# A change to a kernel

A Trainium2 kernel in raw Bass. Each change is traced through the code before it is run; then its result is given, and at the end why.

## The inputs

From the reference program:

~~~python
D_MODEL = 1024
BATCH = 1
SEQ = 256
DEPTH = 2
DEC_BATCH = 8
DEC_SEQ = 8
PAST_LEN = 2048
PAGE_SIZE = 128
BRANCH_WIDTH = D_MODEL // 2
N_BRANCH = 3
LRU_WIDTH = BRANCH_WIDTH
LRU_BLOCKS = 8
LRU_BLOCK = LRU_WIDTH // LRU_BLOCKS
CONV_WIDTH = 4
LRU_C = 8.0
MLA_HEADS = 8
QK_NOPE = 64
QK_ROPE = 32
QK_HEAD = QK_NOPE + QK_ROPE
V_HEAD = BRANCH_WIDTH // MLA_HEADS
Q_LORA = D_MODEL // 4
KV_LORA = D_MODEL // 4
ROPE_THETA = 10000.0
Q_BLOCK = 128
ATTN_SCALE = QK_HEAD ** -0.5
CHUNK = 128
SGU_WIDTH = BRANCH_WIDTH
SGU_GROUPS = 4
SGU_GROUP_DIM = SGU_WIDTH // SGU_GROUPS
D_FF = ((8 * D_MODEL + 3 * 256 - 1) // (3 * 256)) * 256
EPS = 1e-6
NEG_INF = -1e30
OFF_CQ = LRU_WIDTH
OFF_CKV = OFF_CQ + Q_LORA
OFF_KPE = OFF_CKV + KV_LORA
OFF_U = OFF_KPE + QK_ROPE
OFF_V = OFF_U + SGU_WIDTH
OFF_G = OFF_V + SGU_WIDTH
IN_WIDTH = OFF_G + N_BRANCH * D_MODEL
kernel_name = 'hybrid_rglru_mla_chunkmlp_decode_step'
~~~

The reference program's inputs, by name, type and shape:

~~~text
x_prompt: float32 [1, 256, 1024]
x_sample: float32 [8, 8, 1024]
cache_kv_latent: float32 [2, 160, 128, 256]
cache_k_rope: float32 [2, 160, 128, 32]
page_table: int32 [8, 16]
state_rglru_h: float32 [2, 8, 512]
state_rglru_conv: float32 [2, 8, 3, 512]
attn_norm: float32 [2, 1024]
w_in: float32 [2, 1024, 5152]
conv_w: float32 [2, 4, 512]
conv_b: float32 [2, 512]
lru_gate_a_w: float32 [2, 8, 64, 64]
lru_gate_a_b: float32 [2, 8, 64]
lru_gate_x_w: float32 [2, 8, 64, 64]
lru_gate_x_b: float32 [2, 8, 64]
lru_lambda: float32 [2, 512]
q_a_norm: float32 [2, 256]
w_uq: float32 [2, 256, 768]
kv_a_norm: float32 [2, 256]
w_ukv: float32 [2, 256, 1024]
q_nope_norm: float32 [2, 64]
q_rope_norm: float32 [2, 32]
k_nope_norm: float32 [2, 64]
k_rope_norm: float32 [2, 32]
sgu_ln_g: float32 [2, 512]
sgu_ln_b: float32 [2, 512]
sgu_w: float32 [2, 4, 128, 128]
sgu_b: float32 [2, 4, 128]
w_branch: float32 [2, 3, 512, 1024]
w_out: float32 [2, 1024, 1024]
ffn_norm: float32 [2, 1024]
w_gate: float32 [2, 1024, 2816]
w_up: float32 [2, 1024, 2816]
w_down: float32 [2, 2816, 1024]
~~~

## The kernel

This version passes the check below. Parts that the changes do not touch are left out, as marked.

~~~python
from contextlib import ExitStack
import numpy as np
import concourse.bass as bass
from concourse import mybir
DEPTH, D, SEQ, NB, NT = 2, 1024, 256, 8, 8
TS = NB * NT
T = SEQ + TS
KT = D // 128
H, DN, DR, DV = 8, 64, 32, 64
HT = H * NT
KVL = 256
PAGE, NPG, PAST, NPHYS = 128, 16, 2048, 160
# ... lines 13 to 21 left out
GELU_C = float(np.sqrt(2.0 / np.pi))
# ... lines 23 to 31 left out
    at, n = {}, 0
    for name, width in parts:
        at[name] = (n, n + width)
        n += width
    return at, n
VEC, NVEC = _columns((("attn_g", 8), ("ffn_g", 8), ("conv_w", 16), ("conv_b", 4), ("ba", 4), ("bx", 4),
                      ("lam", 4), ("qa_g", 2), ("kva_g", 2), ("qn_g", 1), ("kn_g", 1), ("qr_g", 1),
# ... lines 39 to 45 stand in the diff
    ctx = ExitStack()
    def sb(name, shape, dt=f32, on=None):
        return (on or ctx).enter_context(nc.sbuf_tensor(name, shape, dt))
# ... lines 49 to 53 left out
    ones = sb("ones", [128, 128])
    vec = sb("vec", [128, NVEC])
    rb = sb("rb", [128, T])
    small = sb("small", [128, 48])
    hlast = sb("hlast", [128, 4, 1 + NB])
    convn = sb("convn", [128, 4, 1 + NB, 3])
# ... lines 60 to 66 stand in the diff
    va = sb("va", [128, 4, T], on=st1)
    ua = sb("ua", [128, 4, T], on=st1)
    xpp = sb("xpp", [128, 4, 3 + SEQ], on=st1)
# ... lines 70 to 72 left out
    ti = sb("ti", [128, 4, T], on=st1)
    mu = sb("mu", [128, 4, T], on=st1)
    st1.close()
    y1_hi, y1_lo = sb("y1_hi", [128, 4, T], f32r), sb("y1_lo", [128, 4, T], f32r)
    st = ExitStack()
    comb_hi = sb("comb_hi", [128, 2, 2, 320], f32r, on=st)
    comb_lo = sb("comb_lo", [128, 2, 2, 320], f32r, on=st)
    qabs = sb("qabs", [128, 2, NB, HT], on=st)
    q128 = sb("q128", [128, NB, HT], f32r, on=st)
    latnew = sb("latnew", [TS, KVL + 2], on=st)
# ... lines 83 to 91 stand in the diff
    kpe = sb("kpe", [128, T], on=st2)
    lat = sb("lat", [128, 2, T], on=st2)
# ... lines 94 to 96 left out
    st3 = ExitStack()
    tmp8 = sb("tmp8", [128, KT, T], on=st3)
# ... lines 99 to 102 left out
    ge = sb("ge", [128, 4, T], on=st3)
# ... lines 104 to 108 left out
    ident_r = sb("ident_r", [128, 128], f32r, on=under_wkT)
    mask_r = sb("mask_r", [128, 384], f32r, on=under_wkT)
# ... lines 111 to 119 left out
    vp = sb("vp", [128, 2, H * DV], on=st3)
# ... lines 121 to 134 left out
    tpage = sb("tpage", [128, TBUF, CHUNK, 384], on=st4)
# ... lines 136 to 156 left out
    PS = ctx.enter_context(nc.psum_tensor("PS", [128, 8, 512], f32))
    eps_t = small[:, 47:48]
    def cst(name):
        return const[:, CONST[name][0]:CONST[name][1]]
    def v(name, i=0, n=1):
        return vec[:, VEC[name][0] + i:VEC[name][0] + i + n]
    def f(t):
        return t.bitcast(f32)
    S_E, S_S, S_Q, S_P, S_SP4, S_NSP4, S_HBA, S_HBX, S_GQK, S_HLN = 0, 4, 8, 12, 16, 20, 24, 28, 32, 36
    def sm(c, i=0, n=1):
        return small[:, c + i:c + i + n]
    waits_passed = ctx.enter_context(nc.semaphore("waits_passed"))
    class Signal:
        def __init__(self, name, per_layer, credit=0):
            self.sem = ctx.enter_context(nc.semaphore(name))
            self.per_layer, self.credit = per_layer, credit
        def at(self, l, n):
            return l * self.per_layer + (n + self.credit)
    x_moved = [Signal(f"x_moved{i}", 0) for i in range(2)]
    consts_in = Signal("tables_loaded", 0)
    consts_set = Signal("consts_set", 0)
# ... lines 178 to 184 stand in the diff
    unit_done = Signal("unit_done", UNITS, credit=SLOTS)
    bank_free = [Signal(f"bank_free{b}", BANK_USES[b], credit=1) for b in range(8)]
# ... lines 187 to 199 left out
    uq_copied = Signal("uq_copied", 6)
# ... lines 201 to 216 left out
    lru_h = Signal("lru_scanned", 1)
    y0h = Signal("y0_hi_ready", 1)
    y0_ready = Signal("y0_ready", 1)
    gsq = Signal("gelu_square", 2)
    garg = Signal("gelu_argument", 2)
    gth = Signal("gelu_tanh", 2)
# ... lines 223 to 225 left out
    varsq = Signal("sgu_square", 1)
    var_mm = Signal("sgu_var_sum", 1)
    sgu_rs = Signal("sgu_rs", 1)
    sgu_scaled = Signal("sgu_scaled", 1)
    vln = Signal("sgu_v_ready", 1)
    vT_mm = Signal("sgu_transposed", 3)
    vT = Signal("sgu_v_copied", 3)
    sgu_w = Signal("sgu_weights_masked", 1)
    sgu_mm = Signal("sgu_done", 4)
# ... lines 235 to 241 stand in the diff
    qpe_ready = Signal("query_rotary_ready", 1)
    q_zeroed = Signal("query_rows_zeroed", 1)
# ... lines 244 to 246 left out
    kT_copied = Signal("key_copied", 4)
    kstat = Signal("key_sums", 1)
    krs = Signal("key_rs", 1)
    kT_ready = Signal("key_ready", 1)
    vp_mm = Signal("value_done", 2)
    vp_ready = Signal("value_ready", 2)
    abs_mm = Signal("absorbed_done", 1)
    abs_ready = Signal("absorbed_ready", 1)
# ... lines 255 to 312 left out
    out_sent = Signal("outputs_sent", 16 * 5)
# ... lines 314 to 323 left out
    class Banks:
# ... lines 325 to 329 left out
        def take(self, l, b):
            n = self.last(l, b)
            self.inside[b] += 1
            return n
# ... lines 334 to 343 left out
    banks = Banks()
    block = ctx.enter_context(nc.Block())
    @block.sync
    def _(sp):
# ... lines 348 to 364 left out
        def load_tpages(l, b, c, of):
            at = of[CHUNK * c:CHUNK * c + CHUNK]
            if not (isinstance(b, int) and b == 0 and c < TBUF):
                sp.wait_ge(pt_lo.sem, pt_lo.at(l, b * NCH + (c + 1 - TBUF)))
                sp.wait_ge(pt_rope.sem, pt_rope.at(l, b * NCH + (c + 1 - TBUF)))
# ... lines 370 to 373 left out
        def load_rows(l, q, m, of):
            at = of[2 * m:2 * m + 2]
            if not (isinstance(q, int) and q == 0 and m < 4):
                sp.wait_ge(rows_split.sem, rows_split.at(l, q * (NPG // 2) + (m - 3)))
# ... lines 378 to 392 left out
        def weights(l, u):
            sp.wait_ge(lo_done.sem, l * UNITS + (u - SLOTS + 1))
            sp.dma_start(raw[:, u % SLOTS, :], ins["stream"][bass.ds(l * UNITS + u, 1)].rearrange(
                "o p n -> p (o n)")).then_inc(raw_in[u % SLOTS].sem, 16)
        def layer(l, groups):
            stream(l, 0, 6)
# ... lines 399 to 404 stand in the diff
            sp.wait_ge(sgu_y.sem, sgu_y.at(l, 1))
            sequence(l, 1)
            sp.wait_ge(p_free.sem, p_free.at(l, 1))
# ... lines 408 to 410 left out
            with sp.Fori(0, (NB - 4) // 2) as i:
# ... lines 412 to 448 left out
        sp.wait_ge(out_sent.sem, DEPTH * out_sent.per_layer)
    @block.gpsimd
    def _(pool):
        nc.gpsimd.memset(ones[:], 1.0).then_inc(consts_set.sem, 1)
        with pool.Fori(0, DEPTH) as l:
            pool.wait_ge(h_ready.sem, h_ready.at(l, 0))
            pool.sem_inc(waits_passed, 1)
            pool.dma_start(vec[:], ins["vecs"][bass.ds(l, 1)].rearrange("o p n -> p (o n)")).then_inc(vec_in.sem, 16)
            pool.wait_ge(unit_done.sem, unit_done.at(l, 0))
            pool.sem_inc(waits_passed, 1)
            pool.wait_ge(h_ready.sem, h_ready.at(l, 1))
            pool.sem_inc(waits_passed, 1)
# ... lines 461 to 466 left out
            pool.sem_inc(waits_passed, 1)
            nc.gpsimd.affine_select(out=wsp[:], in_=wsp[:], compare_op=ALU.is_ge, fill=0.0, base=0,
                                    pattern=[[0, 4], [1, 128]], channel_multiplier=-1)
            nc.gpsimd.affine_select(out=wss[:], in_=wss[:], compare_op=ALU.is_ge, fill=0.0, base=0,
                                             pattern=[[0, 4], [1, TS]], channel_multiplier=-1).then_inc(sgu_w.sem, 1)
            nc.gpsimd.memset(qpz[:], 0.0)
            def gelu_argument(n, src):
                pool.wait_ge(gsq.sem, gsq.at(l, n + 1))
                pool.sem_inc(waits_passed, 1)
                nc.gpsimd.tensor_scalar(ge[:], ge[:], 0.044715, 1.0, ALU.mult, ALU.add)
                pool.drain()
                nc.gpsimd.tensor_tensor(ge[:], ge[:], src[:], ALU.mult).then_inc(garg.sem, 1)
            gelu_argument(0, va)
            pool.wait_ge(attw_in.sem, attw_in.at(l, 32))
            pool.sem_inc(waits_passed, 1)
            pool.wait_ge(lru_gated.sem, lru_gated.at(l, 1))
            pool.sem_inc(waits_passed, 1)
# ... lines 484 to 489 stand in the diff
            pool.sem_inc(waits_passed, 1)
            pool.dma_start(outs["lat"][bass.ds(l, 1)].rearrange("o p k t -> p (o k) t"), lat[:]).then_inc(out_sent.sem, 16)
            pool.dma_start(outs["kpe"][bass.ds(l, 1)].rearrange("o p t -> p (o t)"), kpe[0:DR, :]).then_inc(out_sent.sem, 16)
            pool.wait_ge(uq_copied.sem, uq_copied.at(l, 6))
            pool.sem_inc(waits_passed, 1)
            nc.gpsimd.memset(qz[:], 0.0).then_inc(q_zeroed.sem, 1)
            pool.wait_ge(lru_h.sem, lru_h.at(l, 1))
# ... lines 497 to 502 stand in the diff
            pool.wait_ge(qpe_ready.sem, qpe_ready.at(l, 1))
            pool.sem_inc(waits_passed, 1)
            pool.drain()
# ... lines 506 to 515 stand in the diff
            pool.sem_inc(waits_passed, 1)
            pool.dma_start(outs["vrows"][bass.ds(l, 1)].rearrange("o p k t -> p (o k) t"), va[:, :, SEQ:T]).then_inc(out_sent.sem, 16)
            pool.wait_ge(sn_copied.sem, sn_copied.at(l, 1))
            pool.sem_inc(waits_passed, 1)
            pat = [[8, NB], [0, H], [1, NT]]
# ... lines 521 to 523 left out
            nc.gpsimd.affine_select(out=snew[:], in_=snew[:], compare_op=ALU.is_ge, fill=MASKED, base=0,
                                                pattern=[[-8, NB], [0, H], [0, NT]], channel_multiplier=1).then_inc(sn_ready.sem, 1)
            pool.wait_ge(abs_ready.sem, abs_ready.at(l, 1))
            pool.sem_inc(waits_passed, 1)
# ... lines 528 to 540 left out
            def rotary_lo(b, c):
                pool.wait_ge(pt_hi.sem, pt_hi.at(l, b * NCH + (c + 1)))
                pool.sem_inc(waits_passed, 1)
# ... lines 544 to 604 left out
    def _(pe):
        mm = nc.tensor.matmul
# ... lines 607 to 635 left out
        def grouped(out, lhsT, rhss):
            for n, r in enumerate(rhss):
                last = mm(out, lhsT, r, start=n == 0, stop=n == len(rhss) - 1)
            return last
        def project(l):
# ... lines 641 to 644 left out
            pe.wait_ge(bank_free[5].sem, banks.take(l, 5))
            pe.wait_ge(a_copied.sem, a_copied.at(l, 2))
            grouped(PS[:, 5, 0:T], ones[:], [tmp8[:, i, :] for i in (0, 1)]).then_inc(cstat.sem, 1)
# ... lines 648 to 651 left out
            pe.wait_ge(bank_free[6].sem, banks.take(l, 6))
            pe.wait_ge(a_copied.sem, a_copied.at(l, 8))
            grouped(PS[:, 6, 0:T], ones[:], [tmp8[:, i, :] for i in (2, 3)]).then_inc(cstat.sem, 1)
            pe.wait_ge(bank_free[7].sem, banks.take(l, 7))
            pe.wait_ge(a_copied.sem, a_copied.at(l, 9))
            pe.wait_ge(consts_in.sem, 32)
            mm(PS[:, 7, 0:T], cst("blk32"), tmp8[:, 4, :], start=True, stop=True).then_inc(cstat.sem, 1)
# ... lines 659 to 661 left out
            for j in range(4):
                pe.wait_ge(conv_done.sem, conv_done.at(l, j + 1))
                for g in range(2):
                    b = 4 + (2 * j + g) % 4
                    pe.wait_ge(bank_free[b].sem, banks.take(l, b))
                    mm(PS[:, b, 0:T], wgate[:, g, j, :], xc[:, j, :], start=True, stop=True).then_inc(lgate_mm.sem, 1)
            pe.wait_ge(clo.sem, clo.at(l, 1))
            for u, ms in ((13, ((0, 1), (1, 2), (2, 3), (3, 0))), (14, ((0, 1), (1, 2)))):
                pe.wait_ge(lo_done.sem, lo_done.at(l, u + 1))
                for m, b in ms:
                    pe.wait_ge(bank_free[b].sem, banks.take(l, b))
                    last = tiles(PS[:, b, 0:T], u % SLOTS, [(2 * m + k, cq_hi[:, k, :], cq_lo[:, k, :]) for k in range(2)])
                    last.then_inc((unit_done if m == len(ms) - 1 else uq_mm).sem, 1)
            pe.wait_ge(bank_free[4].sem, banks.take(l, 4))
# ... lines 676 to 700 stand in the diff
                pe.wait_ge(bank_free[b].sem, banks.take(l, b))
                c = slice(32 + 128 * (j % 2), 160 + 128 * (j % 2))
                n = 0
                for k in range(2):
                    for w, a in ((comb_hi, lat_hi), (comb_hi, lat_lo), (comb_lo, lat_hi)):
# ... lines 706 to 757 stand in the diff
            mm(PS[0:TS, 2, :], kpe[:, SEQ:T], qpz[:, :, SEQ:T], start=True, stop=False)
            for j in range(4):
# ... lines 760 to 765 stand in the diff
                pe.wait_ge(bank_free[4 + g].sem, banks.take(l, 4 + g))
                for c in range(2):
                    pe.wait_ge(vT.sem, vT.at(l, c + 1))
                    mm(PS[:, 4 + g, 128 * c:128 * c + 128], v_tokens[:, c, 128 * g:128 * g + 128], wsp[:, g, :], start=True, stop=True)
                pe.wait_ge(vT.sem, vT.at(l, 3))
                mm(PS[:, 4 + g, SEQ:T], v_tokens[0:TS, 2, 128 * g:128 * g + 128], wss[:, g, :], start=True, stop=True).then_inc(sgu_mm.sem, 1)
        def prompt_attention(l):
            def scores(h):
                b = h % 2
                pe.wait_ge(bank_free[b].sem, banks.take(l, b))
                mm(PS[:, b, 0:384], ident_r[:], mask_r[:], start=True, stop=False)
                for qt, c0, n in ((0, 0, 128), (1, 128, 256)):
                    t = slice(128 * qt, 128 * qt + 128)
                    mm(PS[:, b, c0:c0 + n], qz[:, h, t], kT[:, h // 2, 0:n], start=False, stop=False)
                    last = mm(PS[:, b, c0:c0 + n], qpz[:, h, t], kpe[:, 0:n], start=False, stop=qt == 1)
                last.then_inc(ps_mm.sem, 1)
            def values(h):
                ob = 4 + h // 2
                if h % 2 == 0:
                    pe.wait_ge(bank_free[ob].sem, banks.take(l, ob))
                pe.wait_ge(ps_pT.sem, ps_pT.at(l, h + 1))
                o = PS[64 * (h % 2):64 * (h % 2) + 64, ob, :]
                mm(o[:, 0:256], vp[:, 0, 64 * h:64 * h + 64], pT[:, h % 2, 0:256], start=True, stop=False)
# ... lines 789 to 795 stand in the diff
                    scores(h + 2)
                b = 2 + h % 2
                pe.wait_ge(ps_prob.sem, ps_prob.at(l, h + 1))
                pe.wait_ge(bank_free[b].sem, banks.take(l, b))
# ... lines 800 to 805 stand in the diff
        def rotary_bank(p, par):
# ... lines 807 to 831 left out
        def seq_max(l, b, par):
            pe.wait_ge(s_m1.sem, s_m1.at(l, b + 1))
            pe.sem_inc(waits_passed, 1)
            nc.tensor.transpose(PS[0:HT, 4 + par, 0:128], m1[:], cst("ident")).then_inc(s_m1T.sem, 1)
        def seq_spread(l, b, par):
            pe.wait_ge(s_diag.sem, s_diag.at(l, b + 1))
            pe.sem_inc(waits_passed, 1)
            mm(PS[:, 4 + par, 128:128 + HT], ones[0:HT, :], mx[:, 1:1 + HT], start=True, stop=True).then_inc(s_mb.sem, 1)
# ... lines 840 to 910 left out
        def pages_end_and_first_round(l):
# ... lines 912 to 946 left out
            pe.wait_ge(y0_ready.sem, y0_ready.at(l, 1))
# ... lines 948 to 953 stand in the diff
            pe.wait_ge(yvh.sem, yvh.at(l, 1))
            pe.wait_ge(y1_ready.sem, y1_ready.at(l, 1))
            pe.sem_inc(waits_passed, 1)
            for o in range(8, 12):
                branch(l, 0, o)
        y_tiles = [(y0_hi, y0_lo), (y1_hi, y1_lo), (y2_hi, y2_lo)]
# ... lines 960 to 962 left out
        def branch(l, r, o):
# ... lines 964 to 967 left out
            pe.wait_ge(bank_free[b].sem, banks.take(l, b))
# ... lines 969 to 976 left out
        def ffn(l):
# ... lines 978 to 984 left out
            def output_unit_ready(m):
                pe.wait_ge(lo_done.sem, lo_done.at(l, U_E + m + 1))
                pe.wait_ge(bank_free[m % 4].sem, banks.take(l, m % 4))
# ... lines 988 to 1049 left out
    def _(act):
        def A(out, in_, func, **kw):
            return nc.scalar.activation(out, in_, func, **kw)
        def release(b):
            act.drain().then_inc(bank_free[b].sem, 1)
        def split(l, c, i=0, step=0):
            u, s, filled = unit_at(c, i, step)
            act.wait_ge(raw_in[s].sem, raw_in[s].at(l, filled * 16 + 16))
            act.wait_ge(unit_done.sem, unit_done.at(l, u - SLOTS + 1))
            A(w_hi[:, s, :], raw[:, s, :], ACT.Copy).then_inc(hi_done.sem, 1)
        def rs(out, sums, width, scale=1.0):
# ... lines 1061 to 1077 left out
        def evac(l, u, bank, dst, sq):
            act.wait_ge(unit_done.sem, unit_done.at(l, u + 1))
            A(dst, PS[:, bank, 0:T], ACT.Copy)
            if sq is not None:
                A(sq, PS[:, bank, 0:T], ACT.Square)
            act.drain().then_inc(a_copied.sem, 1)
            release(bank)
        def log_mean(out, sums, width, scale=1.0):
            A(out, sums, ACT.Ln, scale=scale / width, bias=eps_t[0:out.shape[0], 0:1])
        def root(out):
            return A(out, out, ACT.Exp, scale=-0.5)
# ... lines 1089 to 1095 left out
        def project(l):
# ... lines 1097 to 1137 left out
            A(ge[:], va[:], ACT.Square).then_inc(gsq.sem, 1)
            act.wait_ge(params.sem, params.at(l, 1))
            for j in range(4):
                for g, dst, hb in ((0, tr, S_HBA), (1, ti, S_HBX)):
                    b = 4 + (2 * j + g) % 4
                    act.wait_ge(lgate_mm.sem, lgate_mm.at(l, 2 * j + g + 1))
                    A(dst[:, j, :], PS[:, b, 0:T], ACT.Tanh, scale=0.5, bias=sm(hb, j)).then_inc(lgate.sem, 1)
                    release(b)
            split(l, 15)
            for m, bank in ((0, 1), (1, 2), (2, 3), (3, 0)):
# ... lines 1148 to 1153 left out
                act.drain().then_inc(uq_copied.sem, 1)
                release(bank)
            split(l, 16)
            for m, bank in ((0, 1), (1, 2)):
# ... lines 1158 to 1162 left out
                A(tmp8[:, m, :], PS[:, bank, 0:T], ACT.Square)
                act.drain().then_inc(uq_copied.sem, 1)
                release(bank)
            act.wait_ge(garg.sem, garg.at(l, 1))
            A(ge[:], ge[:], ACT.Tanh, scale=GELU_C).then_inc(gth.sem, 1)
            for j in range(4):
                A(mu[:, j, :], tr[:, j, :], ACT.Tanh, scale=sm(S_SP4, j), bias=sm(S_SP4, j))
            for j in range(4):
                last = A(tr[:, j, :], tr[:, j, :], ACT.Exp, scale=sm(S_NSP4, j), bias=sm(S_NSP4, j))
# ... lines 1172 to 1208 stand in the diff
                A(kT[:, j, :], PS[:, b, 0:T], ACT.Copy)
# ... lines 1210 to 1233 stand in the diff
                last = A(q128[:, :, 32 * jt:32 * jt + 32].rearrange("p b (h t) -> p h b t", h=4),
# ... lines 1235 to 1250 stand in the diff
                act.wait_ge(ps_max.sem, ps_max.at(l, h + 1))
                A(sp_[:, s, 0:128], PS[:, h % 2, 0:128], ACT.Exp, scale=SCALE, bias=cols[:, 2:3], accum_out=cols[:, 4:5])
                A(sp_[:, s, 128:384], PS[:, h % 2, 128:384], ACT.Exp, scale=SCALE, bias=cols[:, 3:4], accum_out=cols[:, 5:6])
                act.drain().then_inc(ps_exp.sem, 1)
                release(h % 2)
            def pair_hi(j):
# ... lines 1257 to 1265 stand in the diff
                if h == 1:
                    act.wait_ge(qpz_ready.sem, qpz_ready.at(l, 1))
# ... lines 1268 to 1271 left out
                A(pT[:, h % 2, :], PS[:, 2 + h % 2, 0:384], ACT.Copy).then_inc(ps_pT.sem, 1)
                release(2 + h % 2)
# ... lines 1274 to 1279 left out
        def pages_hi(l, b, c):
            act.wait_ge(tpage_in[c % TBUF].sem, tpage_in[c % TBUF].at(l, tpages_all(b, c)))
            A(lt_hi[:, c % 2], tpage[:, c % TBUF], ACT.Copy).then_inc(pt_hi.sem, 1)
# ... lines 1283 to 1285 left out
        def seq_rs(l, b, par):
            act.drain()
            A(kss[:, par], kss[:, par], ACT.Exp, scale=-0.5).then_inc(s_rs.sem, 1)
        def page_rows_hi(l, q, m):
# ... lines 1290 to 1293 left out
            A(r_hi[:, at, 0:KVL], rrow[:, src, :], ACT.Copy).then_inc(rows_hi.sem, 1)
# ... lines 1295 to 1435 left out
    def _(dve):
        V = nc.vector
        def release(b):
            dve.drain().then_inc(bank_free[b].sem, 1)
        def split(l, c, i=0, step=0):
            u, s, _ = unit_at(c, i, step)
            dve.wait_ge(hi_done.sem, hi_done.at(l, u + 1))
            V.tensor_tensor(w_lo[:, s, :], raw[:, s, :], f(w_hi[:, s, :]), ALU.subtract).then_inc(lo_done.sem, 1)
        def lo(out, whole, hi_):
            return V.tensor_tensor(out, whole, f(hi_), ALU.subtract)
        def over(t, n, at=1):
            return t.rearrange("p (o t) -> p o t", o=1).to_broadcast([t.shape[0], n, t.shape[1]])
# ... lines 1448 to 1499 left out
        def project(l):
# ... lines 1501 to 1550 left out
            lo(lat_lo[:], lat[:], lat_hi[:]).then_inc(clo.sem, 1)
# ... lines 1552 to 1554 left out
            V.scalar_tensor_tensor(ti[:], ti[:], 1.0, xc[:], ALU.add, ALU.mult).then_inc(lru_gated.sem, 1)
# ... lines 1556 to 1559 left out
            V.tensor_tensor(rt[:, 1, :], PS[:, 4, 0:T], cst("sin"), ALU.mult)
            release(4)
            V.tensor_tensor(kpe[:], kpe[:], cst("cos"), ALU.mult)
            dve.drain()
            V.tensor_tensor(kpe[:], kpe[:], rt[:, 1, :], ALU.add).then_inc(kpe_ready.sem, 1)
            dve.wait_ge(gth.sem, gth.at(l, 1))
            V.scalar_tensor_tensor(va[:], ge[:], 1.0, va[:], ALU.add, ALU.mult).then_inc(gelu.sem, 1)
# ... lines 1567 to 1575 stand in the diff
            dve.wait_ge(qrs.sem, qrs.at(l, 1))
            dve.wait_ge(q_zeroed.sem, q_zeroed.at(l, 1))
            for r in range(2):
                rows = slice(64 * r, 64 * r + 64)
                last = V.scalar_tensor_tensor(qz[rows].rearrange("p (j r) t -> p r j t", r=2)[:, r], qn[rows], sm(S_GQK)[rows],
                                              tmp8[rows, 4:8, :], ALU.mult, ALU.mult)
# ... lines 1582 to 1589 left out
            first_m = mu[:, :, SEQ:T].rearrange("p j (b t) -> p j b t", b=NB)[:, :, :, 0]
# ... lines 1591 to 1595 left out
            for j in range(4):
                V.tensor_tensor_scan(ti[:, j, :], tr[:, j, :], ti[:, j, :], 0.0, ALU.mult, ALU.add)
            dve.drain()
# ... lines 1599 to 1616 stand in the diff
            V.tensor_tensor(tmp8[:, 2:4, :], PS[:, 4:6, 0:T], over(cst("sin"), 2), ALU.mult)
            release(4)
            release(5)
            V.tensor_tensor(qpe[:], qpe[:], over(cst("cos"), 2), ALU.mult)
            dve.drain()
# ... lines 1622 to 1627 stand in the diff
                for jt in range(2):
                    dst = q128[rows, :, 32 * jt:32 * jt + 32].rearrange("p b (h t) -> p h b t", h=4)
# ... lines 1630 to 1632 left out
            release(6)
        def spatial_sums(l):
            dve.wait_ge(sgu_mm.sem, sgu_mm.at(l, 4))
            dve.wait_ge(small_in.sem, small_in.at(l, 64))
            dve.wait_ge(out_sent.sem, out_sent.at(l, 80))
            V.tensor_tensor(va[:], PS[:, 4:8, 0:T], sbias[:], ALU.add)
            for b in range(4, 8):
                release(b)
        def spatial_gelu(l):
            dve.wait_ge(gth.sem, gth.at(l, 2))
            V.scalar_tensor_tensor(ua[:], ge[:], 1.0, ua[:], ALU.add, ALU.mult).then_inc(gelu.sem, 1)
        def spatial_gated(l):
            dve.drain()
            V.scalar_tensor_tensor(va[:], ua[:], 0.5, va[:], ALU.mult, ALU.mult).then_inc(sgu_y.sem, 1)
        def prompt_attention(l):
# ... lines 1648 to 1657 left out
            V.tensor_copy(snew[:].rearrange("p b (h t) -> p h b t", h=H),
                                       PS[0:TS, 2, :].rearrange("p (h b t) -> p h b t", h=H, b=NB)).then_inc(sn_copied.sem, 1)
            release(2)
            def normalised(h):
                s, cols = h % 3, pst[:, h % 3, :]
                dve.wait_ge(ps_exp.sem, ps_exp.at(l, h + 1))
                V.reciprocal(cols[:, 6:8], cols[:, 4:6])
                dve.drain()
# ... lines 1666 to 1674 stand in the diff
            spatial_gelu(l)
            normalised(3)
# ... lines 1677 to 1685 left out
            lo(y2_lo[:], va[:], y2_hi[:]).then_inc(y2_ready.sem, 1)
# ... lines 1687 to 1690 left out
        def pair_lo(l, j):
            dve.wait_ge(y1h.sem, y1h.at(l, j + 1))
            lo(y1_lo[:, j, 0:SEQ], PS[:, 4 + j, 0:SEQ], y1_hi[:, j, 0:SEQ]).then_inc(y1p.sem, 1)
# ... lines 1694 to 1723 left out
            V.tensor_scalar_mul(mx[:, 1:1 + HT], cst("ident")[0:HT, 0:HT], mx[:, 0:1]).then_inc(s_diag.sem, 1)
# ... lines 1725 to 1983 left out
def _layout(p):
    L = range(DEPTH)
    ukv = p["w_ukv"].reshape(DEPTH, 2, 128, H, DN + DV)
    lat = p["cache_kv_latent"].reshape(DEPTH * NPHYS, PAGE, KVL)
# ... lines 1988 to 1990 left out
    bias = p["sgu_b"]
# ... lines 1992 to 2009 left out
def kernel(**inputs):
# ... lines 2011 to 2015 left out
    ins = {k: nc.dram_tensor("in_" + k, list(a.shape), mybir.dt.from_np(a.dtype), kind="ExternalInput").ap() for k, a in arrays.items()}
# ... lines 2017 to 2023 left out
    y, lat, kpe, vr = rows(o["yT"]), rows(o["lat"]), np.swapaxes(o["kpe"], 1, 2), rows(o["vrows"])
# ... lines 2025 to 2031 left out
~~~

## The check

Each version is built for the chip and then run in the instruction-level simulator with its race detector on. The run must end, and the outputs must be finite and agree with the reference within bounds. A version can fail by a data race, a semaphore race, a deadlock, NaN or inf, wrong values, a read of memory that it has not written, or a refusal by the build. The simulator fills memory that was never written with NaN and refuses most reads of bytes that still belong to an earlier tile. The race detector takes semaphore waits and drains, with what follows from them, as order. Queue order serves between TensorE's matmuls and transposes, except in the row-tile case below; on another engine it does not order a compute instruction's write after an earlier compute instruction's read, whatever the distance. It also counts as data races, when nothing orders them, two engines on one PSUM bank and 32-partition quadrant, reads included; two matmuls from different row tiles of one tiling mode into one bank and quadrant; and two Pool instructions in which different Q7 cores both read or both write the same 16 partitions, the cores being counted from each operand's start partition. A wait on an engine's compute instruction covers its earlier compute instructions. Most reads of SBUF or PSUM bytes last written under another tensor's name are refused, padding included.

## Change 1, to the kernel above

~~~diff
--- before.py
+++ after.py
@@ -39,7 +39,7 @@
                       ("kr_g", 1), ("ln_g", 4), ("ln_b", 4), ("h0", 4 * NB), ("conv0", 4 * NB * 3)))
 CONST, NCONST = _columns((("ident", 128), ("blk64", 128), ("blk32", 128), ("rot", 128), ("sel", 512),
                           ("cos", T), ("sin", T), ("mask", 384), ("fold", 128)))
-BANK_USES = [36, 36, 35, 35, 12, 17, 17, 9]
+BANK_USES = [36, 36, 35, 34, 12, 17, 16, 9]
 def build_program(nc, ins, outs):
     f32, f32r, i32 = mybir.dt.float32, mybir.dt.float32r, mybir.dt.int32
     ALU, ACT, AX = mybir.AluOpType, mybir.ActivationFunctionType, mybir.AxisListType
@@ -60,7 +60,11 @@
     table = sb("table", [1, NB * NPG], i32)
     y0_hi, y0_lo = sb("y0_hi", [128, 4, T], f32r), sb("y0_lo", [128, 4, T], f32r)
     under_y2 = ExitStack()
+    under_tokens = ExitStack()
+    ksq = sb("ksq", [128, 4, T], on=under_tokens)
+    under_tokens.close()
     v_tokens = sb("v_tokens", [128, 3, 4 * 128], on=under_y2)
+    wv_first = sb("wv_first", [128, 2, H * DV], on=under_y2)
     under_y2.close()
     y2_hi, y2_lo = sb("y2_hi", [128, 4, T], f32r), sb("y2_lo", [128, 4, T], f32r)
     st1 = ExitStack()
@@ -83,9 +87,6 @@
     snew = sb("snew", [TS, NB, HT], on=st)
     wv = sb("wv", [128, 2, H * DV], on=st)
     st2 = ExitStack()
-    before_scores = ExitStack()
-    ksq = sb("ksq", [128, 4, T], on=before_scores)
-    before_scores.close()
     sp_ = sb("sp_", [128, 3, 384], on=st2)
     pst = sb("pst", [128, 3, 8], on=st2)
     beside_scores = sb("beside_scores", [128, 4 * T - 3 * 384 - 24], on=st2)
@@ -178,7 +179,7 @@
     vec_in = Signal("vec_loaded", 16)
     small_in = Signal("small_weights_loaded", 16 * 4)
     attw_in = Signal("key_weights_loaded", 16 * 2)
-    wv_in = Signal("value_weights_loaded", 16)
+    wv_in = Signal("value_weights_loaded", 16 * 2)
     raw_in = [Signal(f"weights_loaded{s}", 16 * UNITS // SLOTS) for s in range(SLOTS)]
     hi_done = Signal("weights_hi", UNITS)
     lo_done = Signal("weights_lo", UNITS)
@@ -235,7 +236,7 @@
     sgu_y = Signal("sgu_gated", 1)
     y2h = Signal("y2_hi_ready", 1)
     y2_ready = Signal("y2_ready", 1)
-    qstat = Signal("query_sums", 2)
+    qstat = Signal("query_sums", 1)
     qrs = Signal("query_rs", 2)
     qn_ready = Signal("query_scaled", 2)
     qrot_mm = Signal("query_rotated", 2)
@@ -399,6 +400,7 @@
             weights(l, U_D + 2)
             sp.wait_ge(latnew_ready.sem, latnew_ready.at(l, 1))
             sp.wait_ge(qn_ready.sem, qn_ready.at(l, 1))
+            sp.wait_ge(out_sent.sem, out_sent.at(l, 64))
             of = pages_at(0)
             for c in range(NCH):
                 load_tpages(l, 0, c, of)
@@ -484,6 +486,7 @@
             nc.gpsimd.tensor_copy(comb_hi[:, :, :, 32:288], wk_raw[:])
             pool.drain()
             nc.gpsimd.tensor_tensor(comb_lo[:, :, :, 32:288], wk_raw[:], f(comb_hi[:, :, :, 32:288]), ALU.subtract).then_inc(wk_ready.sem, 1)
+            pool.dma_start(wv_first[:], ins["wv"][bass.ds(l, 1)].rearrange("o p a b -> p (o a) b")).then_inc(wv_in.sem, 16)
             pool.wait_ge(kpe_ready.sem, kpe_ready.at(l, 1))
             pool.sem_inc(waits_passed, 1)
             pool.wait_ge(cscaled.sem, cscaled.at(l, 2))
@@ -497,6 +500,12 @@
             pool.sem_inc(waits_passed, 1)
             pool.dma_start(outs["hlast"][bass.ds(l, 1)].rearrange("o p k t -> p (o k) t"), hlast[:]).then_inc(out_sent.sem, 16)
             pool.dma_start(outs["convn"][bass.ds(l, 1)].rearrange("o p k b t -> p (o k) b t"), convn[:]).then_inc(out_sent.sem, 16)
+            pool.wait_ge(abs_mm.sem, abs_mm.at(l, 1))
+            pool.sem_inc(waits_passed, 1)
+            nc.gpsimd.tensor_copy(ident_r[:], cst("ident"))
+            pool.drain()
+            nc.gpsimd.tensor_copy(mask_r[:], cst("mask"))
+            pool.drain()
             pool.wait_ge(y0_ready.sem, y0_ready.at(l, 1))
             pool.sem_inc(waits_passed, 1)
             pool.dma_start(wv[:], ins["wv"][bass.ds(l, 1)].rearrange("o p a b -> p (o a) b")).then_inc(wv_in.sem, 16)
@@ -506,10 +515,6 @@
             for r in range(4):
                 rows = slice(32 * r, 32 * r + 32)
                 nc.gpsimd.tensor_copy(qpz[rows].rearrange("p (j r) t -> p r j t", r=4)[:, r], qpe[rows])
-            pool.drain()
-            nc.gpsimd.tensor_copy(ident_r[:], cst("ident"))
-            pool.drain()
-            nc.gpsimd.tensor_copy(mask_r[:], cst("mask"))
             pool.drain().then_inc(qpz_ready.sem, 1)
             gelu_argument(1, ua)
             pool.wait_ge(vln.sem, vln.at(l, 1))
@@ -676,25 +681,19 @@
             pe.wait_ge(cscaled.sem, cscaled.at(l, 3))
             mm(PS[:, 4, 0:T], cst("rot"), kpe[:], start=True, stop=True).then_inc(krot_mm.sem, 1)
             full_unit(l, 15, 15 % SLOTS, 3)
-            pe.wait_ge(uq_copied.sem, uq_copied.at(l, 4))
+            pe.wait_ge(uq_copied.sem, uq_copied.at(l, 6))
+            rotary_squares = tmp8[:, 0:2, :].rearrange("p j t -> p (j t)")
             for j in range(4):
                 pe.wait_ge(bank_free[4 + j].sem, banks.take(l, 4 + j))
-                last = mm(PS[:, 4 + j, 0:T], cst("blk64"), tmp8[:, 4 + j, :], start=True, stop=True)
+                mm(PS[:, 4 + j, 0:T], cst("blk64"), tmp8[:, 4 + j, :], start=True, stop=True)
+                last = mm(PS[:, 4 + j, T:T + 160], cst("blk32"), rotary_squares[:, 160 * j:160 * j + 160], start=True, stop=True)
             last.then_inc(qstat.sem, 1)
             full_unit(l, 16, 16 % SLOTS, 0)
             pe.wait_ge(bank_free[1].sem, banks.take(l, 1))
             pe.wait_ge(gelu.sem, gelu.at(l, 1))
             grouped(PS[:, 1, 0:T], ones[:], [va[:, j, :] for j in range(4)]).then_inc(mean_mm.sem, 1)
             full_unit(l, 17, 17 % SLOTS, 2)
-            pe.wait_ge(uq_copied.sem, uq_copied.at(l, 6))
-            for j in range(2):
-                pe.wait_ge(bank_free[4 + j].sem, banks.take(l, 4 + j))
-                last = mm(PS[:, 4 + j, 0:T], cst("blk32"), tmp8[:, j, :], start=True, stop=True)
-            last.then_inc(qstat.sem, 1)
             full_unit(l, 18, 18 % SLOTS, 3)
-            pe.wait_ge(bank_free[6].sem, banks.take(l, 6))
-            pe.wait_ge(varsq.sem, varsq.at(l, 1))
-            grouped(PS[:, 6, 0:T], ones[:], [ge[:, j, :] for j in range(4)]).then_inc(var_mm.sem, 1)
             pe.wait_ge(wk_ready.sem, wk_ready.at(l, 1))
             pe.wait_ge(clo.sem, clo.at(l, 2))
             for j, b in enumerate((0, 1, 2, 7)):
@@ -706,52 +705,44 @@
                         last = mm(PS[:, b, 0:T], w[:, k, j // 2, c], a[:, k, :], start=n == 0, stop=n == 5)
                         n += 1
                 last.then_inc(kT_mm.sem, 1)
+            pe.wait_ge(bank_free[6].sem, banks.take(l, 6))
+            pe.wait_ge(varsq.sem, varsq.at(l, 1))
+            grouped(PS[:, 6, 0:T], ones[:], [ge[:, j, :] for j in range(4)]).then_inc(var_mm.sem, 1)
             pe.wait_ge(attw_in.sem, attw_in.at(l, 32))
             pe.wait_ge(qn_ready.sem, qn_ready.at(l, 1))
-            for k, b in ((0, 6), (1, 3)):
+            for k, b in ((0, 4), (1, 5)):
                 pe.wait_ge(bank_free[b].sem, banks.take(l, b))
                 for j in range(4):
                     last = mm(PS[:, b, 128 * j:128 * j + 128], wkT[:, j, 128 * k:128 * k + 128],
                               qz[:, 2 * j:2 * j + 2, SEQ:T], start=True, stop=True)
             last.then_inc(abs_mm.sem, 1)
+            pe.wait_ge(kT_copied.sem, kT_copied.at(l, 4))
+            for j in range(4):
+                pe.wait_ge(bank_free[j].sem, banks.take(l, j))
+                last = mm(PS[:, j, 0:T], cst("blk64"), ksq[:, j, :], start=True, stop=True)
+            last.then_inc(kstat.sem, 1)
             pe.wait_ge(qn_ready.sem, qn_ready.at(l, 2))
             for j in range(2):
                 pe.wait_ge(bank_free[4 + j].sem, banks.take(l, 4 + j))
                 mm(PS[:, 4 + j, 0:T], cst("rot"), qpe[:, j, :], start=True, stop=True).then_inc(qrot_mm.sem, 1)
         def spatial_and_attention_inputs(l):
-            def v_transposed(c, b):
-                n = 128 if c < 2 else TS
+            pe.wait_ge(wv_in.sem, wv_in.at(l, 16))
+            for c, b in ((0, 7), (1, 0)):
                 pe.wait_ge(bank_free[b].sem, banks.take(l, b))
-                pe.sem_inc(waits_passed, 1)
-                for g in range(4):
-                    last = nc.tensor.transpose(PS[0:n, b, 128 * g:128 * g + 128], va[:, g, 128 * c:128 * c + n], cst("ident"))
-                last.then_inc(vT_mm.sem, 1)
-            pe.wait_ge(kT_copied.sem, kT_copied.at(l, 4))
-            for j in range(4):
-                pe.wait_ge(bank_free[j].sem, banks.take(l, j))
-                last = mm(PS[:, j, 0:T], cst("blk64"), ksq[:, j, :], start=True, stop=True)
-            last.then_inc(kstat.sem, 1)
+                for k in range(2):
+                    last = mm(PS[:, b, :], lat[:, k, 128 * c:128 * c + 128], wv_first[:, k, :], start=k == 0, stop=k == 1)
+                last.then_inc(vp_mm.sem, 1)
             pe.wait_ge(qpe_ready.sem, qpe_ready.at(l, 1))
             pe.wait_ge(bank_free[6].sem, banks.take(l, 6))
             for hh in range(4):
                 last = mm(PS[:, 6, 128 * hh:128 * hh + 128], cst("sel")[:, 128 * hh:128 * hh + 128],
                           qpe[:, :, SEQ:T], start=True, stop=True)
             last.then_inc(sel_mm.sem, 1)
-            pe.wait_ge(bank_free[7].sem, banks.take(l, 7))
+            pe.wait_ge(bank_free[1].sem, banks.take(l, 1))
             pe.sem_inc(waits_passed, 1)
             for k in range(2):
-                last = nc.tensor.transpose(PS[0:TS, 7, 128 * k:128 * k + 128], lat[:, k, SEQ:T], cst("ident"))
+                last = nc.tensor.transpose(PS[0:TS, 1, 128 * k:128 * k + 128], lat[:, k, SEQ:T], cst("ident"))
             last.then_inc(latT_mm.sem, 1)
-            pe.wait_ge(vln.sem, vln.at(l, 1))
-            v_transposed(0, 4)
-            v_transposed(1, 5)
-            v_transposed(2, 3)
-            pe.wait_ge(wv_in.sem, wv_in.at(l, 16))
-            for c in range(2):
-                pe.wait_ge(bank_free[c].sem, banks.take(l, c))
-                for k in range(2):
-                    last = mm(PS[:, c, :], lat[:, k, 128 * c:128 * c + 128], wv[:, k, :], start=k == 0, stop=k == 1)
-                last.then_inc(vp_mm.sem, 1)
             pe.wait_ge(kT_ready.sem, kT_ready.at(l, 1))
             pe.wait_ge(bank_free[2].sem, banks.take(l, 2))
             pe.wait_ge(qpz_ready.sem, qpz_ready.at(l, 1))
@@ -760,6 +751,13 @@
                 last = mm(PS[0:TS, 2, 128 * j:128 * j + 128], kT[:, j, SEQ:T], qz[:, 2 * j:2 * j + 2, SEQ:T],
                           start=False, stop=j == 3)
             last.then_inc(sn_mm.sem, 1)
+        def v_transposed(l, c, b):
+            n = 128 if c < 2 else TS
+            pe.wait_ge(bank_free[b].sem, banks.take(l, b))
+            pe.sem_inc(waits_passed, 1)
+            for g in range(4):
+                last = nc.tensor.transpose(PS[0:n, b, 128 * g:128 * g + 128], va[:, g, 128 * c:128 * c + n], cst("ident"))
+            last.then_inc(vT_mm.sem, 1)
         def spatial(l):
             pe.wait_ge(sgu_w.sem, sgu_w.at(l, 1))
             for g in range(4):
@@ -789,7 +787,10 @@
                 mm(o[:, 128:256], vp[:, 1, 64 * h:64 * h + 64], pT[:, h % 2, 256:384], start=False, stop=True).then_inc(ps_pv.sem, 1)
             scores(0)
             scores(1)
-            spatial(l)
+            pe.wait_ge(vln.sem, vln.at(l, 1))
+            v_transposed(l, 0, 4)
+            v_transposed(l, 1, 5)
+            v_transposed(l, 2, 3)
             pe.wait_ge(vp_ready.sem, vp_ready.at(l, 2))
             for h in range(H):
                 if h + 2 < H:
@@ -800,6 +801,8 @@
                 for i in range(3):
                     last = nc.tensor.transpose(PS[:, b, 128 * i:128 * i + 128], sp_[:, h % 3, 128 * i:128 * i + 128], cst("ident"))
                 last.then_inc(ps_tr.sem, 1)
+                if h == 0:
+                    spatial(l)
                 if h:
                     values(h - 1)
             values(H - 1)
@@ -948,6 +951,7 @@
             pe.wait_ge(y2_ready.sem, y2_ready.at(l, 1))
             branch(l, 0, 0)
             branch(l, 0, 1)
+            pe.wait_ge(wv_in.sem, wv_in.at(l, 32))
             sample_values(l)
             for o in range(2, 8):
                 branch(l, 0, o)
@@ -1172,37 +1176,33 @@
             last.then_inc(lra.sem, 1)
             split(l, 17)
             evac(l, 15, 3, ua[:, 0, :], None)
-            act.wait_ge(qstat.sem, qstat.at(l, 1))
-            log_mean(tmp8[:, 4:8, :], PS[:, 4:8, 0:T], DN)
-            for b in range(4, 8):
-                release(b)
+            split(l, 18)
             act.wait_ge(lru_gated.sem, lru_gated.at(l, 1))
             act.wait_ge(lru_clamped.sem, lru_clamped.at(l, 1))
             act.wait_ge(gelu.sem, gelu.at(l, 1))
             A(ge[:], mu[:], ACT.Ln, bias=ones[:, 0:1])
             A(mu[:], mu[:], ACT.Ln, scale=2.0)
             act.drain().then_inc(lru_logs.sem, 1)
-            split(l, 18)
+            act.wait_ge(qstat.sem, qstat.at(l, 1))
+            log_mean(tmp8[:, 4:8, :], PS[:, 4:8, 0:T], DN)
+            log_mean(tmp8[:, 0:2, :].rearrange("p j t -> p (j t)").rearrange("p (b c) -> p b c", b=4), PS[:, 4:8, T:T + 160], DR)
+            for b in range(4, 8):
+                release(b)
             evac(l, 16, 0, ua[:, 1, :], None)
+            evac(l, 17, 2, ua[:, 2, :], None)
             root(tmp8[:, 4:8, :]).then_inc(qrs.sem, 1)
             act.wait_ge(lru_diff.sem, lru_diff.at(l, 1))
             A(mu[:], mu[:], ACT.Exp, scale=0.5).then_inc(lru_mult.sem, 1)
+            root(tmp8[:, 0:2, :]).then_inc(qrs.sem, 1)
             act.wait_ge(centred.sem, centred.at(l, 1))
             A(ge[:], va[:], ACT.Square).then_inc(varsq.sem, 1)
-            evac(l, 17, 2, ua[:, 2, :], None)
-            act.wait_ge(qstat.sem, qstat.at(l, 2))
-            log_mean(tmp8[:, 0:2, :], PS[:, 4:6, 0:T], DR)
-            release(4)
-            release(5)
-            act.wait_ge(var_mm.sem, var_mm.at(l, 1))
-            log_mean(rb[:], PS[:, 6, 0:T], 512, scale=0.25)
-            release(6)
-            root(tmp8[:, 0:2, :]).then_inc(qrs.sem, 1)
-            root(rb[:]).then_inc(sgu_rs.sem, 1)
             evac(l, 18, 3, ua[:, 3, :], None)
+        def v_copied(l, c, b):
+            n = 128 if c < 2 else TS
+            act.wait_ge(vT_mm.sem, vT_mm.at(l, c + 1))
+            A(v_tokens[0:n, c, :], PS[0:n, b, :], ACT.Copy).then_inc(vT.sem, 1)
+            release(b)
         def spatial_and_attention_inputs(l):
-            act.wait_ge(lru_h.sem, lru_h.at(l, 1))
-            A(y0_hi[:], ti[:], ACT.Copy).then_inc(y0h.sem, 1)
             act.wait_ge(qn_ready.sem, qn_ready.at(l, 1))
             for j, b in enumerate((0, 1, 2, 7)):
                 act.wait_ge(kT_mm.sem, kT_mm.at(l, j + 1))
@@ -1210,24 +1210,22 @@
                 A(ksq[:, j, :], PS[:, b, 0:T], ACT.Square)
                 act.drain().then_inc(kT_copied.sem, 1)
                 release(b)
+            act.wait_ge(var_mm.sem, var_mm.at(l, 1))
             A(ge[:], ua[:], ACT.Square).then_inc(gsq.sem, 1)
-            def v_copied(c, b):
-                n = 128 if c < 2 else TS
-                act.wait_ge(vT_mm.sem, vT_mm.at(l, c + 1))
-                A(v_tokens[0:n, c, :], PS[0:n, b, :], ACT.Copy).then_inc(vT.sem, 1)
-                release(b)
-            act.wait_ge(sgu_scaled.sem, sgu_scaled.at(l, 1))
-            for j in range(4):
-                last = A(va[:, j, :], va[:, j, :], ACT.Identity, scale=sm(S_HLN, j), bias=v("ln_b", j))
-            last.then_inc(vln.sem, 1)
+            act.wait_ge(lru_h.sem, lru_h.at(l, 1))
+            A(y0_hi[:], ti[:], ACT.Copy).then_inc(y0h.sem, 1)
             act.wait_ge(kstat.sem, kstat.at(l, 1))
             log_mean(ksq[:], PS[:, 0:4, 0:T], DN)
             for b in range(4):
                 release(b)
+            log_mean(rb[:], PS[:, 6, 0:T], 512, scale=0.25)
+            release(6)
             root(ksq[:]).then_inc(krs.sem, 1)
-            v_copied(0, 4)
-            v_copied(1, 5)
-            v_copied(2, 3)
+            root(rb[:]).then_inc(sgu_rs.sem, 1)
+            for c, b in ((0, 7), (1, 0)):
+                act.wait_ge(vp_mm.sem, vp_mm.at(l, c + 1))
+                A(vp[:, c, :], PS[:, b, :], ACT.Copy).then_inc(vp_ready.sem, 1)
+                release(b)
             act.wait_ge(y0_ready.sem, y0_ready.at(l, 1))
             act.wait_ge(sel_mm.sem, sel_mm.at(l, 1))
             for jt in range(2):
@@ -1235,16 +1233,14 @@
                          PS[:, 6, :].rearrange("p (h j b t) -> p h j b t", h=4, j=2, b=NB)[:, :, jt], ACT.Copy)
             last.then_inc(q128_hi.sem, 1)
             act.wait_ge(latT_mm.sem, latT_mm.at(l, 1))
-            A(latnew[:, 0:KVL], PS[0:TS, 7, 0:KVL], ACT.Copy)
+            A(latnew[:, 0:KVL], PS[0:TS, 1, 0:KVL], ACT.Copy)
             A(latnew[:, KVL:], ones[0:TS, 0:2], ACT.Copy)
-            release(7)
-            for c in range(2):
-                act.wait_ge(vp_mm.sem, vp_mm.at(l, c + 1))
-                A(vp[:, c, :], PS[:, c, :], ACT.Copy).then_inc(vp_ready.sem, 1)
-                release(c)
+            release(1)
             act.drain().then_inc(latnew_ready.sem, 1)
-            act.wait_ge(garg.sem, garg.at(l, 2))
-            A(ge[:], ge[:], ACT.Tanh, scale=GELU_C).then_inc(gth.sem, 1)
+            act.wait_ge(sgu_scaled.sem, sgu_scaled.at(l, 1))
+            for j in range(4):
+                last = A(va[:, j, :], va[:, j, :], ACT.Identity, scale=sm(S_HLN, j), bias=v("ln_b", j))
+            last.then_inc(vln.sem, 1)
         def prompt_attention(l):
             def exps(h):
                 s, cols = h % 3, pst[:, h % 3, :]
@@ -1257,9 +1253,15 @@
                 act.wait_ge(ps_pv.sem, ps_pv.at(l, 2 * j + 2))
                 A(y1_hi[:, j, 0:SEQ], PS[:, 4 + j, 0:SEQ], ACT.Copy).then_inc(y1h.sem, 1)
             exps(0)
+            v_copied(l, 0, 4)
+            v_copied(l, 1, 5)
+            v_copied(l, 2, 3)
             for h in range(H):
                 if h + 1 < H:
                     exps(h + 1)
+                if h == 1:
+                    act.wait_ge(garg.sem, garg.at(l, 2))
+                    A(ge[:], ge[:], ACT.Tanh, scale=GELU_C).then_inc(gth.sem, 1)
                 if h == 4:
                     act.wait_ge(sgu_y.sem, sgu_y.at(l, 1))
                     A(y2_hi[:], va[:], ACT.Copy).then_inc(y2h.sem, 1)
@@ -1567,9 +1569,9 @@
             dve.wait_ge(lra.sem, lra.at(l, 1))
             V.tensor_scalar_max(mu[:], mu[:], 1e-30).then_inc(lru_clamped.sem, 1)
             split(l, 17)
+            split(l, 18)
             dve.wait_ge(lru_logs.sem, lru_logs.at(l, 1))
             V.tensor_tensor(mu[:], mu[:], ge[:], ALU.subtract).then_inc(lru_diff.sem, 1)
-            split(l, 18)
             dve.wait_ge(mean_mm.sem, mean_mm.at(l, 1))
             V.scalar_tensor_tensor(va[:], over(PS[:, 1, 0:T], 4), -1.0 / 512, va[:], ALU.mult, ALU.add).then_inc(centred.sem, 1)
             release(1)
@@ -1599,18 +1601,16 @@
             V.tensor_copy(hlast[:, :, 0], ti[:, :, SEQ - 1])
             V.tensor_copy(hlast[:, :, 1:], ti[:, :, SEQ:T].rearrange("p j (b t) -> p j b t", b=NB)[:, :, :, NT - 1])
             dve.drain().then_inc(lru_h.sem, 1)
+            dve.wait_ge(abs_mm.sem, abs_mm.at(l, 1))
+            for k, b in ((0, 4), (1, 5)):
+                last = V.tensor_copy(qabs[:, k].rearrange("p b (h t) -> p h b t", h=H),
+                                     PS[:, b, :].rearrange("p (h b t) -> p h b t", h=H, b=NB))
+            last.then_inc(abs_ready.sem, 1)
+            for b in (4, 5):
+                release(b)
             dve.wait_ge(qrs.sem, qrs.at(l, 2))
             V.scalar_tensor_tensor(qpe[:], qpe[:], v("qr_g"), tmp8[:, 0:2, :], ALU.mult, ALU.mult).then_inc(qn_ready.sem, 1)
         def spatial_and_attention_inputs(l):
-            dve.wait_ge(sgu_rs.sem, sgu_rs.at(l, 1))
-            V.tensor_tensor(va[:], va[:], over(rb[:], 4), ALU.mult).then_inc(sgu_scaled.sem, 1)
-            dve.wait_ge(abs_mm.sem, abs_mm.at(l, 1))
-            for k, b in ((0, 6), (1, 3)):
-                last = V.tensor_copy(qabs[:, k].rearrange("p b (h t) -> p h b t", h=H),
-                                     PS[:, b, :].rearrange("p (h b t) -> p h b t", h=H, b=NB))
-            last.then_inc(abs_ready.sem, 1)
-            for b in (6, 3):
-                release(b)
             dve.wait_ge(y0h.sem, y0h.at(l, 1))
             lo(y0_lo[:], ti[:], y0_hi[:]).then_inc(y0_ready.sem, 1)
             dve.wait_ge(qrot_mm.sem, qrot_mm.at(l, 2))
@@ -1622,6 +1622,8 @@
             V.tensor_tensor(qpe[:], qpe[:], tmp8[:, 2:4, :], ALU.add).then_inc(qpe_ready.sem, 1)
             dve.wait_ge(krs.sem, krs.at(l, 1))
             V.tensor_tensor(kT[:], kT[:], ksq[:], ALU.mult).then_inc(kT_ready.sem, 1)
+            dve.wait_ge(sgu_rs.sem, sgu_rs.at(l, 1))
+            V.tensor_tensor(va[:], va[:], over(rb[:], 4), ALU.mult).then_inc(sgu_scaled.sem, 1)
             dve.wait_ge(q128_hi.sem, q128_hi.at(l, 1))
             for r in (1, 3):
                 rows = slice(32 * r, 32 * r + 32)
@@ -1666,9 +1668,9 @@
                 V.tensor_scalar_mul(sp_[:, s, 0:128], sp_[:, s, 0:128], cols[:, 6:7])
                 V.tensor_scalar_mul(sp_[:, s, 128:384], sp_[:, s, 128:384], cols[:, 7:8]).then_inc(ps_prob.sem, 1)
             normalised(0)
-            spatial_sums(l)
             masked_max(2)
             normalised(1)
+            spatial_sums(l)
             masked_max(3)
             normalised(2)
             masked_max(4)
~~~

### Trace

1. Hunks in order.
 - BANK_USES: bank 3 35→34, bank 6 17→16.
 - `ksq` moves under `v_tokens`; `wv_first` is new beside `v_tokens`; the old `ksq` place goes.
 - `wv_in` per layer becomes 32; `qstat` becomes 1.
 - SP adds a wait for `out_sent` 64 before the page loads.
 - Pool: new DMA to `wv_first`; `ident_r`/`mask_r` copies move behind an `abs_mm` wait.
 - PE: both query sums share banks 4-7; var moves after kT; abs moves to banks 4, 5; kstat, value, latT and v transposes move; `spatial` runs inside h == 0.
 - PE adds a wait for `wv_in` 32 before `sample_values`.
 - ACT and DVE are reordered to match.

2. Bank counts. Bank 3 had abs, kstat, vT and now has kstat, vT: one fewer. Bank 6 had qstat, var, abs, sel and now has qstat, var, sel: one fewer. Bank 4 had two qstats, qrot, vT and now has qstat, abs, qrot, vT; bank 5 is the same. Bank 7 trades latT for a value product; bank 1 trades a value product for latT; bank 0 keeps kT, kstat, value. The constants 34 and 16 agree.

3. Shapes. T = 256 + 64 = 320. `rotary_squares` is 2*320 = 640 columns, four pieces of 160. Columns 320..479 fit the 512 of a bank. The second `start=True` in a bank clears written bits, but neither product accumulates further, so the data of the first stays, as the Trainium skill's PSUM page says. ACT reads `[128, 4, 160]` into a view of the same shape. Closed.

4. Overlay. `v_tokens` is 3*512*4 = 6144 bytes and `wv_first` is 2*512*4 = 4096; the total of 10240 equals `y2_hi` plus `y2_lo`. `ksq` takes bytes 0..5119, outside `wv_first` at 6144..10239. Does the v copy overwrite `ksq` early? It follows `exps(0)`, hence scores, hence `kT_ready`, which is signalled by the DVE multiply that reads `ksq`. Closed. `y2_lo` covers `wv_first`, but is written after `sgu_y`, long after `vp_mm`.

5. `ident_r` and `mask_r` lie under wkT. The last wkT read signals `abs_mm`, and Pool now has `pool.wait_ge(abs_mm.sem, abs_mm.at(l, 1))` before both copies. PE reads them after `qpz_ready`, which is incremented on a later drain. Closed.

6. Early chain. `split(l, 18)` on ACT needs an earlier unit; PE units 15 and 16 need, among other things, the `uq_copied` 6 and gate releases that precede it. `lru_logs` follows on ACT, then qstat. `root(tmp8[:, 4:8, :])` comes after the drains in the releases and evac. PE abs needs `qn_ready` 1, which DVE gives before its own `abs_mm` wait; DVE then releases banks 4 and 5 and gives `qn_ready` 2 for qrot. No cycle.

7. Attention chain. `scores(0)` and `scores(1)` take banks 0 and 1, freed by the c = 1 value copy and by the latT copy. v transposes take 4, 5, 3, freed by DVE rotation and the kstat read. At h = 0 PE issues `scores(2)`, the transpose of head 0, then `spatial`. DVE does normalised(0), masked_max(2), normalised(1), then `spatial_sums`; ACT has done exps(0), the v copies and exps(1), so each has its input. `values(0)` at h = 1 waits for bank 4, released by `spatial_sums`. ACT's `garg` 2 comes from Pool, after `gsq` 2 and the earlier waits there for `abs_mm`, `y0_ready` and `qpe_ready`. No cycle; the last head keeps its order.

8. `qabs` is now written before ACT may have finished reading `ti` for `y0_hi`. The earlier DVE order also wrote `qabs` ahead of the `y0_lo` read of `ti`, which would have failed on an overlap, so these bytes are disjoint. Lines 70-72 are left out, so the exact offsets cannot be formed.

9. The semaphore `wv_in`. In layer 0 there are two increments of 16:
 `pool.dma_start(wv_first[:], ...).then_inc(wv_in.sem, 16)` and, later, `pool.dma_start(wv[:], ...).then_inc(wv_in.sem, 16)`.
 PE waits `wv_in.at(l, 16)` before reading `wv_first`. Is the second DMA held until the first has landed? Between them Pool waits for `kpe_ready`, `cscaled`, `uq_copied`, `lru_h`, `abs_mm` and `y0_ready`.
 The `abs_mm` product is issued on PE ahead of the `wv_in` wait. `y0_ready` comes from DVE after `y0h`, which ACT gives after `lru_h`, before the value copies. None descends from the landing of `wv_first` or from PE's wait. By these waits alone, both DMAs can be in flight.

10. Does sharing Pool's queue close this? The Trainium skill's DMA page says two DMAs in flight on one semaphore can pass a wait before the first has landed, because the second's engines fill the count, and that queue position does not order completion. With 16 engines, 15 increments of the first and 1 of the second make 16. So the wait at 16 can be met by different increments. This holds if both DMAs are in flight. In layer 1 the target is 32 + 16. The wait at 32 before `sample_values` is the total and is safe.

11. The same shape stands in `sp.wait_ge(out_sent.sem, out_sent.at(l, 64))`. Four DMAs (lat, kpe, hlast, convn) should give 64, and vrows adds 16 after `vln`, which depends on none of the four landing. By the waits alone, SP may still be waiting then. DVE's wait at 80 is a total. The printed waits on multi-DMA semaphores such as `consts_in` 32, `attw_in` 32 and `small_in` 64 all ask for totals, and slots have separate semaphores.

12. Weighing. Banks, overlays, shapes and the wait graph close. What remains is `wv_in` at 16, followed by `out_sent` at 64; both are partial counts, which by the waits alone would allow a later DMA's increments to stand for an earlier one's. The first is met first in program order. A stale read of `wv_first` would be its consequence. The remaining doubt is whether the detector takes DMAs of one queue as finishing in order. The forecast is a semaphore race on `wv_in`.

Verdict before the run: it fails with a semaphore race (chance of passing: 40 in 100).

### Result

The version passed the check.

## Why change 1 passed

A near version failed with a data race:

~~~text
RaceCondition: Single-core race (core 0)
WRITE(tpage) without proper synchronization with prior op READ(lat) that updates outputs_sent to 16, but this WRITE only waited on outputs_sent >= 0. Both are SDMA packets (numbered per (queue, engine) ring, over the whole run, in the order their producers registered them): prior is packets on SWDGE queue 0 (qPoolDynamic) engines 0,1,2,3,4,5,6,7,8,9,10,11,12,13,14,15 (#8 on engine 0); current is packets on HWDGE queue of SP (qSPDynamicHW) engines 0,1,2,3,4,5,6,7,8,9,10,11,12,13,14,15 (#26 on engine 0): different DMA queues, and nothing but a waited semaphore orders packets across queues. Remed [cut]
[cut]
~~~

From that version to this one (the hunks that bear on the fault; 4 others are left out):

~~~diff
--- before.py
+++ after.py
@@ -180,5 +180,5 @@
     small_in = Signal("small_weights_loaded", 16 * 4)
     attw_in = Signal("key_weights_loaded", 16 * 2)
-    wv_in = Signal("value_weights_loaded", 16)
+    wv_in = Signal("value_weights_loaded", 16 * 2)
     raw_in = [Signal(f"weights_loaded{s}", 16 * UNITS // SLOTS) for s in range(SLOTS)]
     hi_done = Signal("weights_hi", UNITS)
@@ -401,4 +401,5 @@
             sp.wait_ge(latnew_ready.sem, latnew_ready.at(l, 1))
             sp.wait_ge(qn_ready.sem, qn_ready.at(l, 1))
+            sp.wait_ge(out_sent.sem, out_sent.at(l, 64))
             of = pages_at(0)
             for c in range(NCH):
@@ -486,5 +487,5 @@
             pool.drain()
             nc.gpsimd.tensor_tensor(comb_lo[:, :, :, 32:288], wk_raw[:], f(comb_hi[:, :, :, 32:288]), ALU.subtract).then_inc(wk_ready.sem, 1)
-            pool.dma_start(wv[:], ins["wv"][bass.ds(l, 1)].rearrange("o p a b -> p (o a) b")).then_inc(wv_in.sem, 16)
+            pool.dma_start(wv_first[:], ins["wv"][bass.ds(l, 1)].rearrange("o p a b -> p (o a) b")).then_inc(wv_in.sem, 16)
             pool.wait_ge(kpe_ready.sem, kpe_ready.at(l, 1))
             pool.sem_inc(waits_passed, 1)
@@ -506,4 +507,7 @@
             nc.gpsimd.tensor_copy(mask_r[:], cst("mask"))
             pool.drain()
+            pool.wait_ge(y0_ready.sem, y0_ready.at(l, 1))
+            pool.sem_inc(waits_passed, 1)
+            pool.dma_start(wv[:], ins["wv"][bass.ds(l, 1)].rearrange("o p a b -> p (o a) b")).then_inc(wv_in.sem, 16)
             pool.wait_ge(qpe_ready.sem, qpe_ready.at(l, 1))
             pool.sem_inc(waits_passed, 1)
~~~

The easiest place to break is the first page load of a layer. `load_tpages(l, 0, c, of)` on SP writes `tpage`, and the message names that write against the `lat` output DMA on Pool's queue, so the bytes overlap.

In the kernel before change 1, no printed SP wait there named `out_sent`. The protection was likely indirect. The single `wv` DMA was issued on Pool's queue after the four output DMAs. PE waited for it, ACT copied the value products, and `latnew_ready` followed, on which SP waits. Change 1 issues the load PE waits for ahead of the `lat` DMA, so that chain no longer covers it. The near version shows this: "only waited on outputs_sent >= 0".

`sp.wait_ge(out_sent.sem, out_sent.at(l, 64))` closes it: four DMAs of 16 each (`lat`, `kpe`, `hlast`, `convn`). The rule comes from the message: only a waited semaphore orders packets across queues.

The second load, to `wv`, shares `wv_in` with `wv_first`, and the checker accepted the partial waits, `wv_in` at 16 and `out_sent` at 64. An increment that a wait did not count is safe when it is ordered after the wait or after the increments that the wait counted; the message does not show which order held here. The DMA page says two DMAs in flight on one semaphore can let a lower wait pass early. The pass does not settle that for the chip.

The trace in hindsight. Step 12 went wrong: "The forecast is a semaphore race on `wv_in`." It rests on step 10, "So the wait at 16 can be met by different increments.", which holds only if both DMAs are in flight; no printed wait holds the second `wv_in` DMA behind PE's wait, but `pool.drain()` stands twice between the two DMAs and was not weighed. What was assumed is that both DMAs can be in flight. The run reported no race on it, and the doubt that step 12 had named was another, whether the detector takes DMAs of one queue as finishing in order. The printed code could have raised a caution: in the old order the `wv` load came after the output DMAs on Pool's queue, and SP's page loads had no printed `out_sent` wait, yet that kernel passed. That suggests the detector takes a later packet's write in a ring as coming after an earlier packet's read.

Step 11 looked at the `out_sent` wait only as a partial count. It never asked which access the added line protects, namely `tpage` over `lat`, nor what the moved `wv` load had covered before. So the real risk stayed unvisited.

The bank counts of step 2, the bytes of step 4 and the wait chains of steps 5 to 7 hold on recount.

To carry over. When a DMA whose completion is waited on moves earlier in its queue, list the older DMAs whose reads it used to stand behind and find the wait that now covers each one's buffer before reuse. Before a partial count on a shared DMA semaphore is taken as a race, list the waits and the drains that stand between its DMAs on the issuing engine.
